# A change to a kernel

A Trainium2 kernel in Tile. Each change is traced through the code before it is run; then its result is given, and at the end why.

## The inputs

From the reference program:

~~~python
D_MODEL = 1024
BATCH = 1
SEQ = 2048
DEPTH = 2
CHUNK = 64
Q_BLOCK = 128
CONV_K = 4
EPS = 1e-6
GLA_HEADS = 4
GLA_DK = 64
GLA_DV = 128
GLA_QK = GLA_HEADS * GLA_DK
GLA_WIDTH = GLA_HEADS * GLA_DV
GLA_GATE_RANK = 16
GLA_GATE_TEMP = 16.0
DIFF_HEADS = 4
DIFF_DH = 64
DIFF_DV = 2 * DIFF_DH
DIFF_QK = DIFF_HEADS * 2 * DIFF_DH
DIFF_WIDTH = DIFF_HEADS * DIFF_DV
MIX_WIDTH = GLA_WIDTH + DIFF_WIDTH
GLA_CONV_WIDTH = 2 * GLA_QK + GLA_WIDTH
SPLIT_SIZES = (GLA_QK, GLA_QK, GLA_WIDTH, GLA_GATE_RANK, GLA_WIDTH,
               DIFF_QK, DIFF_QK, DIFF_WIDTH, DIFF_WIDTH)
IN_WIDTH = 2 * GLA_QK + 2 * GLA_WIDTH + GLA_GATE_RANK + 2 * DIFF_QK + 2 * DIFF_WIDTH
kernel_name = "hybrid_gla_diffattn_adaln_trunk"
_drawn_inputs = setup_inputs
def setup_inputs(seed: int = 0) -> dict:
    key = jax.random.key(seed)
    ks = jax.random.split(key, 18)
    f32 = jnp.float32
    L, D = DEPTH, D_MODEL
    n = lambda k, s, sc: (jax.random.normal(k, s, f32) * sc)
    return {
        "x": n(ks[0], (BATCH, SEQ, D), 1.0),
        "c": n(ks[1], (BATCH, D), 1.0),
        "w_ada": n(ks[2], (L, D, 3 * D), 0.5 * D ** -0.5),
        "b_ada": n(ks[3], (L, 3 * D), 0.02),
        "norm_g": 1.0 + n(ks[4], (L, D), 0.02),
        "w_in": n(ks[5], (L, D, IN_WIDTH), D ** -0.5),
        "conv_w": n(ks[6], (L, CONV_K, GLA_CONV_WIDTH), CONV_K ** -0.5),
        "w_gk": n(ks[7], (L, GLA_GATE_RANK, GLA_QK), GLA_GATE_RANK ** -0.5),
        "b_gk": n(ks[8], (L, GLA_QK), 0.1),
        "gla_norm_g": 1.0 + n(ks[9], (L, GLA_DV), 0.02),
        "qn_g": 1.0 + n(ks[10], (L, DIFF_DH), 0.02),
        "kn_g": 1.0 + n(ks[11], (L, DIFF_DH), 0.02),
        "lam_q1": n(ks[12], (L, DIFF_DH), 0.1),
        "lam_k1": n(ks[13], (L, DIFF_DH), 0.1),
        "lam_q2": n(ks[14], (L, DIFF_DH), 0.1),
        "lam_k2": n(ks[15], (L, DIFF_DH), 0.1),
        "diff_norm_g": 1.0 + n(ks[16], (L, DIFF_DV), 0.02),
        "w_out": n(ks[17], (L, MIX_WIDTH, D), MIX_WIDTH ** -0.5),
    }
def setup_inputs(seed=0):
    import zlib
    import numpy as np
    out = dict(_drawn_inputs(seed))
    spreads = {}
    factors = {'b_ada': 2.755,
     'norm_g': 8.0,
     'w_gk': 3.956,
     'b_gk': 8.0,
     'gla_norm_g': 8.0,
     'qn_g': 8.0,
     'kn_g': 8.0,
     'lam_q1': 8.0,
     'lam_k1': 8.0,
     'lam_q2': 8.0,
     'lam_k2': 8.0,
     'diff_norm_g': 8.0}
    for name, (base, spread) in spreads.items():
        noise = np.random.default_rng([zlib.crc32(name.encode()), seed]).standard_normal(out[name].shape)
        drawn = base * np.exp(spread * noise) if base else spread * noise
        out[name] = __import__('jax').numpy.asarray(drawn.astype(out[name].dtype))
    for name, factor in factors.items():
        out[name] = (out[name] * factor).astype(out[name].dtype)
    return out
~~~

## The kernel

This version passes the check below. Parts that the changes do not touch are left out, as marked.

~~~python
import math
from contextlib import ExitStack
import concourse.bass as bass
import concourse.tile as tile
from concourse import mybir
from concourse.masks import make_identity
from concourse._compat import with_exitstack
F32 = mybir.dt.float32
F32R = mybir.dt.float32r
BF16 = mybir.dt.bfloat16
AF = mybir.ActivationFunctionType
ALU = mybir.AluOpType
AX = mybir.AxisListType
PSUM = bass.MemoryType.PSUM
DRAM = bass.MemoryType.DRAM
P = 128
D = 1024
KT = D // P
UT = 512
TT = UT // P
CH = 64
EPS = 1e-6
NEG = -1e30
C_GQ, C_GV, C_GLR, C_GZ, C_D = 0, 512, 1024, 1040, 1552
@with_exitstack
def trunk_kernel(ctx, tc, x, c, w_ada, b_ada, norm_g, w_in, conv_w, w_gk, b_gk, gla_norm_g,
                 qn_g, kn_g, lam_q1, lam_k1, lam_q2, lam_k2, diff_norm_g, w_out, out):
    nc = tc.nc
    L = w_in.shape[0]
    S = x.shape[1]
    NU = S // UT
    xin, outf = x[0], out[0]
    pool = lambda name, bufs, **kw: ctx.enter_context(tc.tile_pool(name=name, bufs=bufs, **kw))
    cst = pool("cst", 1)
    p_h = pool("p_h", 1)
# ... lines 36 to 49 stand in the diff
    ps_s = pool("ps_s", 2, space=PSUM)
    ps_t = pool("ps_t", 1, space=PSUM)
    ps_o = pool("ps_o", 1, space=PSUM)
    dram = pool("dram", 1, space=DRAM)
    V, A, G, T = nc.vector, nc.scalar, nc.gpsimd, nc.tensor
    def acc():
        return ps_a.tile([P, 512], F32, tag="acc", name="acc")
    def sc():
        return ps_s.tile([P, 512], F32, tag="sc", name="sc")
    def tp():
        return ps_t.tile([P, 512], F32, tag="tp", name="tp")
    def po():
        return ps_o.tile([P, 512], F32, tag="po", name="po")
    def t2(shape=(P, 512), dt=F32):
        return p_t.tile(list(shape), dt, tag="t2", name="t2")
    ident = cst.tile([P, P], F32, name="ident")
    make_identity(nc, ident)
    ones = cst.tile([P, P], F32, name="ones")
    V.memset(ones, 1.0)
    mhalf = cst.tile([P, 16], F32, name="mhalf")
    V.memset(mhalf, -0.5)
    tri = cst.tile([P, P], F32, name="tri")
    G.memset(tri, 1.0 / 16.0)
    G.affine_select(out=tri, in_=tri, pattern=[[-1, P]], compare_op=ALU.is_gt, fill=0.0, base=0,
                    channel_multiplier=1)
    V.memset(tri[CH:P, 0:CH], 0.0)
    chk = cst.tile([P, 2], F32, name="chk")
    V.memset(chk, 0.0)
    V.memset(chk[0:CH, 0:1], 1.0 / 16.0)
    V.memset(chk[CH:P, 1:2], 1.0 / 16.0)
    mrow = cst.tile([1, P], BF16, name="mrow")
    V.memset(mrow, 0.0)
    V.memset(mrow[:, 0:CH], 1.0)
    mcol = cst.tile([1, CH], BF16, name="mcol")
    V.memset(mcol, NEG)
    R_C, R_N, R_B, R_CW = 0, 8, 8 + 8 * L, 8 + 24 * L
    R_GG, R_Q, R_K, R_DG = 8 + 56 * L, 8 + 57 * L, 8 + 58 * L, 8 + 59 * L
    NR = 8 + 60 * L
    rows = p_x.tile([P, P], F32, tag="x", name="rows")
# ... lines 89 to 91 left out
    nc.sync.dma_start(rows[R_N:R_N + 8 * L, :], norm_g.rearrange("l (k p) -> (l k) p", p=P))
    for l in range(L):
        nc.sync.dma_start(rows[R_B + 16 * l:R_B + 16 * l + 16, :],
                          b_ada[l, 0:2 * D].rearrange("(k p) -> k p", p=P))
    nc.sync.dma_start(rows[R_CW:R_CW + 32 * L, :], conv_w.rearrange("l j (k p) -> (l j k) p", p=P))
    nc.sync.dma_start(rows[R_GG:R_GG + L, :], gla_norm_g)
    for half in range(2):
        nc.sync.dma_start(rows[R_Q:R_Q + L, half * 64:half * 64 + 64], qn_g)
        nc.sync.dma_start(rows[R_K:R_K + L, half * 64:half * 64 + 64], kn_g)
    nc.sync.dma_start(rows[R_DG:R_DG + L, :], diff_norm_g)
    vec = cst.tile([P, P], F32, name="vec")
    vps = tp()
    T.transpose(vps[:, 0:P], rows, ident)
    V.tensor_copy(vec, vps[:, 0:P])
    cact = cst.tile([P, KT], F32, name="cact")
    A.activation(cact, vec[:, R_C:R_C + KT], AF.Tanh, scale=0.5)
    V.scalar_tensor_tensor(cact, cact, 1.0, vec[:, R_C:R_C + KT], op0=ALU.add, op1=ALU.mult)
    V.tensor_scalar(cact, cact, 0.5, None, op0=ALU.mult)
    class Layer:
        pass
    layers = []
    for l in range(L):
        y = Layer()
        y.lam_init = 0.8 - 0.6 * math.exp(-0.3 * l)
        y.G = cst.tile([P, 1], F32, name=f"G{l}")
        V.scalar_tensor_tensor(y.G, vec[:, R_Q + l:R_Q + l + 1], 0.125, vec[:, R_K + l:R_K + l + 1],
                               op0=ALU.mult, op1=ALU.mult)
        y.gg = cst.tile([P, 1], F32, name=f"gg{l}")
        V.tensor_scalar(y.gg, vec[:, R_GG + l:R_GG + l + 1], 0.5, None, op0=ALU.mult)
        y.dg = cst.tile([P, 1], F32, name=f"dg{l}")
        V.tensor_scalar(y.dg, vec[:, R_DG + l:R_DG + l + 1], 0.5 * (1.0 - y.lam_init), None, op0=ALU.mult)
        y.cw = lambda j, ct, l=l: vec[:, R_CW + 32 * l + 8 * j + ct:R_CW + 32 * l + 8 * j + ct + 1]
        lm = t2((P, 4, 64))
        for i, v_ in enumerate((lam_q1, lam_k1, lam_q2, lam_k2)):
            nc.sync.dma_start(lm[:, i, :], v_[l:l + 1, :].broadcast_to([P, 64]))
        V.tensor_tensor(lm[:, 0, :], lm[:, 0, :], lm[:, 1, :], op=ALU.mult)
        V.tensor_tensor(lm[:, 1, :], lm[:, 2, :], lm[:, 3, :], op=ALU.mult)
        l2 = p_sm.tile([P, 2], F32, tag="l2", name="l2", bufs=1)
        V.tensor_reduce(l2, lm[:, 0:2, :], axis=AX.X, op=ALU.add)
        A.activation(l2, l2, AF.Exp)
        y.nlam = cst.tile([P, 1], F32, name=f"nlam{l}")
        V.tensor_tensor(y.nlam, l2[:, 1:2], l2[:, 0:1], op=ALU.subtract)
        V.tensor_scalar(y.nlam, y.nlam, y.lam_init, None, op0=ALU.subtract)
        layers.append(y)
    def gate_weights(l):
        y = layers[l]
        y.wgk = cst.tile([33, 256], F32, tag="wgk", name=f"wgk{l}")
        nc.sync.dma_start(y.wgk[0:16, :], w_gk[l])
        nc.sync.dma_start(y.wgk[16:32, :], w_gk[l])
        nc.sync.dma_start(y.wgk[32:33, :], b_gk[l:l + 1, :])
        y.wglr = cst.tile([P, KT, 32], F32R, tag="wglr", name=f"wglr{l}")
        gr = t2((P, KT, 16))
# ... lines 144 to 184 stand in the diff
        A.copy(hi, raw)
        G.tensor_tensor(lo, raw, hi.bitcast(F32), op=ALU.subtract)
        return hi, lo
    def load_w(src, n=None):
        raw = p_raw.tile([P, 512], F32, tag="raw", name="raw")
# ... lines 190 to 199 stand in the diff
                t = 2 * pr + i
                xt = p_x.tile([P, D], F32, tag="x", name="xt")
                nc.sync.dma_start(xt, xsrc(u, t))
                ss = p_sm.tile([P, 1], F32, tag="xss", name="xss")
                junk = t2((P, D), BF16)
                A.activation(junk, xt, AF.Square, accum_out=ss)
                V.tensor_scalar(ss, ss, 1.0 / D, EPS, op0=ALU.mult, op1=ALU.add)
                rs = p_sm.tile([P, 1], F32, tag="xrs", name="xrs")
# ... lines 208 to 215 stand in the diff
                        T.transpose(ps[:, j * 256 + i * P:j * 256 + i * P + P], xs[i][:, k * P:(k + 1) * P], ident)
                hf = t2()
                for j in range(2):
                    k = 2 * kk + j
                    A.activation(hf[:, j * 256:j * 256 + 256], ps[:, j * 256:j * 256 + 256], AF.Identity,
                                 scale=y.A[:, k:k + 1], bias=y.B[:, k:k + 1])
                hi = hhi[:, 2 * kk:2 * kk + 2, pr * 256:pr * 256 + 256]
                lo = hlo[:, 2 * kk:2 * kk + 2, pr * 256:pr * 256 + 256]
# ... lines 224 to 259 stand in the diff
            V.memset(state["halo"], 0.0)
# ... lines 261 to 275 stand in the diff
                t = 2 * pr + i
                T.matmul(yp[:, i * 256:i * 256 + 256], gT[:, t * P:(t + 1) * P], y.wgk, start=True, stop=True)
            e1 = t2()
            A.activation(e1, yp, AF.Abs)
            A.activation(e1, e1, AF.Exp, scale=-1.0)
# ... lines 281 to 293 stand in the diff
                o_ = pair * 8 + 2 * t
# ... lines 295 to 336 stand in the diff
                up = sc()
                for hd in range(4):
                    hs = slice((hd % 2) * 64, (hd % 2) * 64 + 64)
                    T.matmul(up[hs, (hd // 2) * P:(hd // 2) * P + P], E[rs, t, hd * 64:hd * 64 + 64],
                             vN[rs, t, hd * P:(hd + 1) * P], start=True, stop=True)
                Sn = p_sm.tile([P, 2, P], F32, tag="S", name="S")
                for pair in range(2):
# ... lines 344 to 385 stand in the diff
        Vt = p_kv.tile([P, TT, P], F32, tag="V", name="Vt")
        qk = []
        for t in range(TT):
            sq = t2((P, 256))
            A.activation(sq, banks[t][:, 0:256], AF.Square)
            V.tensor_reduce(ss[:, t, :], sq.rearrange("p (a n) -> p a n", a=4), axis=AX.X, op=ALU.add)
            V.tensor_scalar(ss[:, t, :], ss[:, t, :], 1.0 / 64, EPS, op0=ALU.mult, op1=ALU.add)
# ... lines 393 to 403 stand in the diff
        for g in range(4):
            ps = tp()
            for t in range(TT):
                T.transpose(ps[:, t * P:(t + 1) * P], qk[t][:, g].rearrange("p a n -> p (a n)"), ident)
            if g < 2:
                A.activation(qh[:, g, :], ps, AF.Copy, scale=y.G)
                V.scalar_tensor_tensor(ql[:, g, :], ps, y.G, qh[:, g, :].bitcast(F32), op0=ALU.mult, op1=ALU.subtract)
# ... lines 411 to 423 stand in the diff
            nc.sync.dma_start(a.bitcast(F32), KD[j][hd])
            b = p_kv.tile([P, TT, P], F32, tag="V", name="Vj")
            nc.sync.dma_start(b, VD[j][hd])
            Ks.append(a)
            Vs.append(b)
# ... lines 429 to 462 stand in the diff
                for i in range(w):
# ... lines 464 to 472 stand in the diff
            V.scalar_tensor_tensor(ss[:, 1:2], ss[:, 0:1], 1.0 / P, r[:, 1:2], op0=ALU.mult, op1=ALU.add)
# ... lines 474 to 523 stand in the diff
    import numpy as _np
    import concourse.bacc as _bacc
    import concourse.tile as _tile
    from concourse import mybir as _mybir
    from concourse.bass_utils import run_bass_kernel_spmd as _run
    nc = _bacc.Bacc("TRN2", target_bir_lowering=False, num_devices=1, dynamic_dma_scratch_size=1024)
    arrays, args = {}, []
    for name in _INS:
        a = _np.ascontiguousarray(inputs[name])
        arrays[f"in_{name}_dram"] = a
        args.append(nc.dram_tensor(f"in_{name}_dram", a.shape, _mybir.dt.from_np(a.dtype), kind="ExternalInput").ap())
    shape = inputs['x'].shape
    args.append(nc.dram_tensor("out_0_dram", shape, _mybir.dt.float32, kind="ExternalOutput").ap())
    with _tile.TileContext(nc) as tc:
        trunk_kernel(tc, *args)
    r = _run(nc, [arrays], core_ids=[0])
    return r.results[0]["out_0_dram"]
~~~

## The check

Each version is built for the chip and then run in the instruction-level simulator with its race detector on. The run must end, and the outputs must be finite and agree with the reference within bounds. A version can fail by a data race, a semaphore race, a deadlock, NaN or inf, wrong values, a read of memory that it has not written, or a refusal by the build. The simulator fills memory that was never written with NaN and refuses most reads of bytes that still belong to an earlier tile. Tile gives a tile its slot at its first write; tiles of one tag take their slots in the order in which the code first writes them, while other ready work may be reordered; a deadlock over slots is found when the kernel is built.

## Change 1, to the kernel above

~~~diff
--- before.py
+++ after.py
@@ -36,14 +36,14 @@
     p_x = pool("p_x", 2)
     p_t = pool("p_t", 6)
     p_raw = pool("p_raw", 4)
-    p_w = pool("p_w", 4)
+    p_w = pool("p_w", 3)
     p_oT = pool("p_oT", 8)
     p_s = pool("p_s", 3)
-    p_at = pool("p_at", 3)
+    p_at = pool("p_at", 2)
     p_kv = pool("p_kv", 5)
-    p_q = pool("p_q", 3)
-    p_g = pool("p_g", 2)
-    p_r = pool("p_r", 3)
+    p_q = pool("p_q", 4)
+    p_o = pool("p_o", 1)
+    p_r = pool("p_r", 2)
     p_z = pool("p_z", 2)
     p_sm = pool("p_sm", 4)
     ps_a = pool("ps_a", 4, space=PSUM)
@@ -144,41 +144,86 @@
         nc.sync.dma_start(gr, w_in[l, :, C_GLR:C_GLR + 16].rearrange("(k p) n -> p k n", p=P))
         V.tensor_copy(y.wglr[:, :, 0:16], gr)
         V.tensor_tensor(y.wglr[:, :, 16:32], gr, y.wglr[:, :, 0:16].bitcast(F32), op=ALU.subtract)
-    def ada_part(l, part):
+    def ada_part(l, part, wait):
         y = layers[l]
-        am = p_x.tile([P, D], F32, tag="x", name="am")
-        for k in range(KT):
-            for hf in range(2):
+        if part < 2:
+            ps = None
+        else:
+            y.gate = cst.tile([P, D], F32, tag="gate", name=f"gate{l}")
+            nc.sync.dma_start(y.gate, b_ada[l:l + 1, 2 * D:3 * D].broadcast_to([P, D]))
+        sv = None
+        for hf in range(2):
+            am = p_x.tile([P, 512], F32, tag="am", name="am", bufs=1)
+            for k in range(KT):
                 wr = p_raw.tile([P, 512], F32, tag="raw", name="wr")
                 nc.sync.dma_start(wr, w_ada[l, k * P:(k + 1) * P, part * D + hf * 512:part * D + hf * 512 + 512])
-                sl = am[:, hf * 512:hf * 512 + 512]
                 if k == 0:
-                    V.tensor_scalar(sl, wr, cact[:, k:k + 1], None, op0=ALU.mult)
+                    V.tensor_scalar(am, wr, cact[:, k:k + 1], None, op0=ALU.mult)
                 else:
-                    V.scalar_tensor_tensor(sl, wr, cact[:, k:k + 1], sl, op0=ALU.mult, op1=ALU.add)
-        if part < 2:
+                    V.scalar_tensor_tensor(am, wr, cact[:, k:k + 1], am, op0=ALU.mult, op1=ALU.add)
+                yield ("pe", 0, wait)
             ps = tp()
-            for j in range(KT):
-                T.matmul(ps[:, 2 * j:2 * j + 1], am[:, j * P:(j + 1) * P], ones[:, 0:1], start=True, stop=True)
-            bv = vec[:, R_B + 16 * l + 8 * part:R_B + 16 * l + 8 * part + 8]
-            sv = cst.tile([P, KT], F32, name=f"mod{l}_{part}")
-            V.tensor_tensor(sv, ps[:, 0:16].rearrange("p (k o) -> p k o", o=2)[:, :, 0], bv, op=ALU.add)
-            if part == 0:
-                y.B = sv
+            if part < 2:
+                for j in range(4):
+                    T.matmul(ps[:, 2 * j:2 * j + 1], am[:, j * P:(j + 1) * P], ones[:, 0:1], start=True, stop=True)
+                c0 = R_B + 16 * l + 8 * part + 4 * hf
+                if hf == 0:
+                    sv = cst.tile([P, KT], F32, name=f"mod{l}_{part}")
+                V.tensor_tensor(sv[:, 4 * hf:4 * hf + 4], ps[:, 0:8].rearrange("p (k o) -> p k o", o=2)[:, :, 0],
+                                vec[:, c0:c0 + 4], op=ALU.add)
             else:
-                y.A = cst.tile([P, KT], F32, name=f"A{l}")
-                V.scalar_tensor_tensor(y.A, sv, 1.0, vec[:, R_N + 8 * l:R_N + 8 * l + 8],
-                                       op0=ALU.add, op1=ALU.mult)
-        else:
-            y.gate = cst.tile([P, D], F32, tag="gate", name=f"gate{l}")
-            br = p_x.tile([1, D], F32, tag="x", name="br")
-            nc.sync.dma_start(br, b_ada[l:l + 1, 2 * D:3 * D])
-            for hf in range(2):
-                ps = tp()
-                T.matmul(ps, ones, am[:, hf * 512:hf * 512 + 512], start=True, stop=False)
-                T.matmul(ps, ones[0:1, :], br[:, hf * 512:hf * 512 + 512], start=False, stop=True)
-                V.tensor_copy(y.gate[:, hf * 512:hf * 512 + 512], ps)
+                T.matmul(ps, ones, am, start=True, stop=True)
+                sl = y.gate[:, hf * 512:hf * 512 + 512]
+                V.tensor_tensor(sl, ps, sl, op=ALU.add)
+            yield ("pe", 0.9, 1.0)
+        if part == 0:
+            y.B = sv
+        elif part == 1:
+            y.A = cst.tile([P, KT], F32, name=f"A{l}")
+            V.scalar_tensor_tensor(y.A, sv, 1.0, vec[:, R_N + 8 * l:R_N + 8 * l + 8], op0=ALU.add, op1=ALU.mult)
+        done("ada", l, part)
     state = {}
+    events = {}
+    clock = [0.0]
+    def done(*ev):
+        events[ev] = clock[0]
+    def need(*ev, lag=0.0):
+        return ("need", ev, lag)
+    def pe(cost, wait=0.0):
+        return ("pe", cost, wait)
+    def run_streams(streams):
+        st = [dict(g=g, ready=0.0, need=None) for g in streams]
+        while st:
+            for e in st:
+                if e["need"] is not None:
+                    ev, lag = e["need"]
+                    if ev not in events or clock[0] < events[ev] + lag:
+                        continue
+                    e["need"] = None
+                if e["ready"] > clock[0]:
+                    continue
+                try:
+                    y = next(e["g"])
+                except StopIteration:
+                    st.remove(e)
+                    break
+                if y[0] == "need":
+                    e["need"] = (y[1], y[2])
+                else:
+                    clock[0] += y[1]
+                    e["ready"] = clock[0] + y[2]
+                break
+            else:
+                nxt = []
+                for e in st:
+                    if e["need"] is not None:
+                        ev, lag = e["need"]
+                        if ev in events:
+                            nxt.append(max(events[ev] + lag, e["ready"]))
+                    else:
+                        nxt.append(e["ready"])
+                assert nxt, [e["need"] for e in st]
+                clock[0] = max(min(nxt), clock[0]) + 1e-6
     def split_w(raw):
         hi = p_w.tile([P, 512], F32R, tag="whi", name="whi")
         lo = p_w.tile([P, 512], F32R, tag="wlo", name="wlo")
@@ -190,10 +235,14 @@
         dst = raw if n is None else raw.rearrange("p (g n) -> p g n", n=n)
         nc.sync.dma_start(dst, src)
         return raw
-    def prep(l, u, xsrc):
+    def silu2(dst, ps, shape=(P, 512)):
+        th = t2(shape)
+        A.activation(th, ps, AF.Tanh, scale=0.5)
+        V.scalar_tensor_tensor(dst, th, 1.0, ps, op0=ALU.add, op1=ALU.mult)
+    def prep_gen(l, u, xsrc):
         y = layers[l]
-        hhi = p_h.tile([P, KT, UT], F32R, tag="hhi", name="hhi")
-        hlo = p_h.tile([P, KT, UT], F32R, tag="hlo", name="hlo")
+        key = l * NU + u
+        yield need("ada", l, 1)
         for pr in range(TT // 2):
             xs = []
             for i in range(2):
@@ -208,8 +257,15 @@
                 G.tensor_tensor(rs, ss, mhalf[:, 0:1], op=ALU.pow)
                 V.tensor_scalar(xt, xt, rs, None, op0=ALU.mult)
                 xs.append(xt)
+            if pr == 0:
+                yield need("free_h", key)
+                state["hhi"] = p_h.tile([P, KT, UT], F32R, tag="hhi", name="hhi")
+                state["hlo"] = p_h.tile([P, KT, UT], F32R, tag="hlo", name="hlo")
+            else:
+                yield pe(0, 8)
+            hhi, hlo = state["hhi"], state["hlo"]
             for kk in range(KT // 2):
-                ps = sc()
+                ps = tp()
                 for j in range(2):
                     k = 2 * kk + j
                     for i in range(2):
@@ -224,36 +280,69 @@
                 hv = hf.rearrange("p (j n) -> p j n", j=2)
                 V.tensor_copy(hi, hv)
                 V.tensor_tensor(lo, hv, hi.bitcast(F32), op=ALU.subtract)
-        return hhi, hlo
-    def proj_T(l, col, h):
-        hhi, hlo = h
-        banks = [acc() for _ in range(4)]
+                yield pe(0.44, 1.2)
+        done("h", key)
+    def proj_T(l, col, banks):
+        hhi, hlo = state["hhi"], state["hlo"]
         for k in range(KT):
             hi, lo = split_w(load_w(w_in[l, k * P:(k + 1) * P, col:col + 512]))
             for j in range(4):
                 cs = slice(j * P, (j + 1) * P)
+                if k == 0:
+                    banks.append(acc())
                 T.matmul(banks[j], hi[:, cs], hhi[:, k, :], start=(k == 0), stop=False)
                 T.matmul(banks[j], hi[:, cs], hlo[:, k, :], start=False, stop=False)
                 T.matmul(banks[j], lo[:, cs], hhi[:, k, :], start=False, stop=(k == KT - 1))
-        return banks
-    def proj_N(load, h):
-        hhi, hlo = h
-        banks = [acc() for _ in range(TT)]
+                yield pe(0.65)
+    def mm3(bank, ahi, alo, hi, lo, first, last):
+        T.matmul(bank, ahi, hi, start=first, stop=False)
+        T.matmul(bank, ahi, lo, start=False, stop=False)
+        T.matmul(bank, alo, hi, start=False, stop=last)
+    def proj_N(load, banks):
+        hhi, hlo = state["hhi"], state["hlo"]
         for k in range(KT):
             hi, lo = split_w(load(k))
             for t in range(TT):
                 ts_ = slice(t * P, (t + 1) * P)
-                T.matmul(banks[t], hhi[:, k, ts_], hi, start=(k == 0), stop=False)
-                T.matmul(banks[t], hhi[:, k, ts_], lo, start=False, stop=False)
-                T.matmul(banks[t], hlo[:, k, ts_], hi, start=False, stop=(k == KT - 1))
-        return banks
-    def silu2(dst, ps, shape=(P, 512)):
-        th = t2(shape)
-        A.activation(th, ps, AF.Tanh, scale=0.5)
-        V.scalar_tensor_tensor(dst, th, 1.0, ps, op0=ALU.add, op1=ALU.mult)
-    def gla(l, u, h):
+                if k == 0:
+                    banks.append(acc())
+                mm3(banks[t], hhi[:, k, ts_], hlo[:, k, ts_], hi, lo, k == 0, k == KT - 1)
+                yield pe(0.65)
+    def to_oT(blocks, gain):
+        ps = tp()
+        for t in range(TT):
+            T.transpose(ps[:, t * P:(t + 1) * P], blocks[t], ident)
+        o2 = p_oT.tile([P, 2, UT], F32R, tag="oT", name="oT")
+        A.activation(o2[:, 0, :], ps, AF.Copy, scale=gain)
+        V.scalar_tensor_tensor(o2[:, 1, :], ps, gain, o2[:, 0, :].bitcast(F32), op0=ALU.mult, op1=ALU.subtract)
+        return o2
+    GL = {}
+    def conv_evac(l, u, grp, banks):
         y = layers[l]
-        hhi, hlo = h
+        halo = state["halo"]
+        res = []
+        for j in range(4):
+            ct = 4 * grp + j
+            ub = p_t.tile([P, UT + 4], F32, tag="ub", name="ub", bufs=2)
+            V.tensor_copy(ub[:, 0:3], halo[:, ct, :])
+            A.copy(ub[:, 3:3 + UT], banks[j])
+            V.tensor_copy(halo[:, ct, :], ub[:, UT:UT + 3])
+            cv = t2()
+            V.tensor_scalar(cv, ub[:, 0:UT], y.cw(0, ct), None, op0=ALU.mult)
+            for tap in range(1, 4):
+                V.scalar_tensor_tensor(cv, ub[:, tap:tap + UT], y.cw(tap, ct), cv, op0=ALU.mult, op1=ALU.add)
+            if ct < 2:
+                dst = GL["qT"][:, ct, :]
+            else:
+                dst = p_q.tile([P, UT], F32, tag="qk", name="uT", bufs=4)
+            silu2(dst, cv)
+            res.append(dst)
+        return res
+    def gla_gen(l, u):
+        y = layers[l]
+        key = l * NU + u
+        yield need("h", key, lag=2.0)
+        hhi, hlo = state["hhi"], state["hlo"]
         if u == 0:
             gate_weights(l)
             state["halo"] = cst.tile([P, 8, 3], F32, tag="halo", name=f"halo{l}")
@@ -261,15 +350,15 @@
             s0 = p_sm.tile([P, 2, P], F32, tag="S", name="S")
             V.memset(s0, 0.0)
             state["S"] = s0
-        halo = state["halo"]
         gps = po()
         for k in range(KT):
             T.matmul(gps[0:32, :], y.wglr[:, k, :], hhi[:, k, :], start=(k == 0), stop=False)
             T.matmul(gps[0:32, :], y.wglr[:, k, :], hlo[:, k, :], start=False, stop=(k == KT - 1))
-        gT = t2((33, 512))
+        gT = p_q.tile([33, 512], F32, tag="qk", name="gT", bufs=4)
         V.memset(gT[32:33, :], 1.0)
         V.tensor_copy(gT[0:32, :], gps[0:32, :])
-        la = p_g.tile([P, TT, 256], F32, tag="la", name="la", bufs=1)
+        yield pe(3.5, 1.5)
+        la = p_q.tile([P, TT, 256], F32, tag="q", name="la")
         for pr in range(2):
             yp = sc()
             for i in range(2):
@@ -281,13 +370,15 @@
             A.activation(e1, e1, AF.Ln, bias=1.0)
             V.scalar_tensor_tensor(la[:, 2 * pr:2 * pr + 2, :].rearrange("p a n -> p (a n)"), yp, 0.0, e1,
                                    op0=ALU.min, op1=ALU.subtract)
-        E = p_g.tile([P, TT, 256], F32, tag="E", name="E", bufs=1)
+        yield pe(1.8, 6.5)
+        E = p_q.tile([P, TT, 256], F32, tag="q", name="E")
         for pr in range(2):
             bp = sc()
             for i in range(2):
                 t = 2 * pr + i
                 T.matmul(bp[:, i * 256:i * 256 + 256], tri, la[:, t, :], start=True, stop=True)
             A.activation(E[:, 2 * pr:2 * pr + 2, :].rearrange("p a n -> p (a n)"), bp, AF.Exp)
+        yield pe(1.8)
         ap_ = tp()
         for pair in range(2):
             for t in range(TT):
@@ -295,42 +386,37 @@
                 T.matmul(ap_[:, o_:o_ + 2], la[:, t, pair * P:pair * P + P], chk, start=True, stop=True)
         a_sb = p_sm.tile([P, 2, 8], F32, tag="a_sb", name="a_sb", bufs=2)
         A.activation(a_sb.rearrange("p a n -> p (a n)"), ap_[:, 0:16], AF.Exp)
-        qT = p_g.tile([P, 2, UT], F32, tag="qT", name="qT", bufs=1)
+        GL["qT"] = p_q.tile([P, 2, UT], F32, tag="q", name="qT")
+        qT = GL["qT"]
+        yield pe(1.8)
+        done("gate", key)
+        yield need("conv", key, 0, lag=8.0)
+        cvs = GL["cv0"]
         vN = p_s.tile([P, TT, 512], F32, tag="s", name="vN")
-        for grp in range(2):
-            banks = proj_T(l, C_GQ + 512 * grp, h)
-            for j in range(4):
-                ct = 4 * grp + j
-                ub = p_t.tile([P, UT + 4], F32, tag="ub", name="ub", bufs=2)
-                V.tensor_copy(ub[:, 0:3], halo[:, ct, :])
-                A.copy(ub[:, 3:3 + UT], banks[j])
-                V.tensor_copy(halo[:, ct, :], ub[:, UT:UT + 3])
-                cv = t2()
-                V.tensor_scalar(cv, ub[:, 0:UT], y.cw(0, ct), None, op0=ALU.mult)
-                for tap in range(1, 4):
-                    V.scalar_tensor_tensor(cv, ub[:, tap:tap + UT], y.cw(tap, ct), cv, op0=ALU.mult, op1=ALU.add)
-                dst = qT[:, ct, :] if ct < 2 else t2()
-                silu2(dst, cv)
-                if ct < 2:
-                    continue
-                ps = tp()
-                for t in range(TT):
-                    T.transpose(ps[:, t * P:(t + 1) * P], dst[:, t * P:(t + 1) * P], ident)
-                pv = ps.rearrange("p (t n) -> p t n", t=TT)
-                if ct < 4:
-                    ek = E[:, :, (ct - 2) * P:(ct - 1) * P]
-                    V.tensor_tensor(ek, pv, ek, op=ALU.mult)
-                else:
-                    A.copy(vN[:, :, (ct - 4) * P:(ct - 3) * P], pv)
-        banks = proj_N(lambda k: load_w(w_in[l, k * P:(k + 1) * P, C_GZ:C_GZ + 512]), h)
-        sz = p_s.tile([P, TT, 512], F32, tag="s", name="szg")
-        for t in range(TT):
-            silu2(sz[:, t, :], banks[t])
+        def tr(src):
+            ps = tp()
+            for t in range(TT):
+                T.transpose(ps[:, t * P:(t + 1) * P], src[:, t * P:(t + 1) * P], ident)
+            return ps.rearrange("p (t n) -> p t n", t=TT)
+        for j in range(2):
+            pv = tr(cvs[2 + j])
+            ek = E[:, :, j * P:(j + 1) * P]
+            V.tensor_tensor(ek, pv, ek, op=ALU.mult)
+            yield pe(0.44, 3.0)
+        done("ktr", key)
+        yield need("conv", key, 1, lag=5.0)
+        cvs = GL["cv1"]
+        for j in range(4):
+            pv = tr(cvs[j])
+            A.copy(vN[:, :, j * P:(j + 1) * P], pv)
+            yield pe(0.44, 3.0)
+        done("vtr", key)
         Sp = state["S"]
         ss = p_sm.tile([P, TT, 4], F32, tag="gss", name="gss", bufs=2)
         wv = p_sm.tile([P, TT, 4], F32, tag="gw", name="gw", bufs=2)
+        osb = p_o.tile([P, TT, 512], F32, tag="osb", name="osb")
         for t in range(TT):
-            ops_ = [po(), sc()]
+            ops_ = [po(), tp()]
             for par in range(2):
                 cidx = 2 * t + par
                 rs = slice(par * CH, par * CH + CH)
@@ -344,42 +430,38 @@
                     V.scalar_tensor_tensor(Sn[:, pair, :], Sp[:, pair, :], a_sb[:, pair, cidx:cidx + 1],
                                            up[:, pair * P:pair * P + P], op0=ALU.mult, op1=ALU.add)
                 Sp = Sn
+                yield pe(0.87, 0.9)
                 for hd in range(4):
                     hs = slice((hd % 2) * 64, (hd % 2) * 64 + 64)
-                    T.matmul(ops_[hd % 2][rs, (hd // 2) * P:(hd // 2 + 1) * P], qT[hs, hd // 2, cidx * CH:cidx * CH + CH],
-                             Sp[hs, hd // 2, :], start=True, stop=True)
+                    T.matmul(ops_[hd % 2][rs, (hd // 2) * P:(hd // 2 + 1) * P],
+                             qT[hs, hd // 2, cidx * CH:cidx * CH + CH], Sp[hs, hd // 2, :], start=True, stop=True)
+                yield pe(0.87)
             sq = t2()
             for i in range(2):
                 A.activation(sq[:, i * 256:i * 256 + 256], ops_[i][:, 0:256], AF.Square)
             V.tensor_reduce(ss[:, t, :], sq.rearrange("p (a n) -> p a n", a=4), axis=AX.X, op=ALU.add)
             V.tensor_scalar(ss[:, t, :], ss[:, t, :], 1.0 / P, 4096.0 * EPS, op0=ALU.mult, op1=ALU.add)
             G.tensor_tensor(wv[:, t, :], ss[:, t, :], mhalf[:, 0:4], op=ALU.pow)
-            for hd in range(4):
-                zs = sz[:, t, hd * P:(hd + 1) * P]
-                pi = 2 * (hd % 2) + hd // 2
-                V.scalar_tensor_tensor(zs, ops_[hd % 2][:, (hd // 2) * P:(hd // 2 + 1) * P], wv[:, t, pi:pi + 1], zs,
-                                       op0=ALU.mult, op1=ALU.mult)
+            for i in range(2):
+                V.tensor_tensor(osb[:, t, :].rearrange("p (a b n) -> p b a n", b=2, n=P)[:, i],
+                                ops_[i][:, 0:256].rearrange("p (a n) -> p a n", n=P),
+                                wv[:, t, 2 * i:2 * i + 2].unsqueeze(2).to_broadcast([P, 2, P]), op=ALU.mult)
+            yield pe(0, 3.0)
         state["S"] = Sp
-        oT = []
+        GL["osb"] = osb
+        done("scan", key)
+        yield need("gz", key, lag=3.0)
         for hd in range(4):
-            oT.append(to_oT([sz[:, t, hd * P:(hd + 1) * P] for t in range(TT)], y.gg))
-        return oT
-    def to_oT(blocks, gain):
-        ps = tp()
-        for t in range(TT):
-            T.transpose(ps[:, t * P:(t + 1) * P], blocks[t], ident)
-        o2 = p_oT.tile([P, 2, UT], F32R, tag="oT", name="oT")
-        A.activation(o2[:, 0, :], ps, AF.Copy, scale=gain)
-        V.scalar_tensor_tensor(o2[:, 1, :], ps, gain, o2[:, 0, :].bitcast(F32), op0=ALU.mult, op1=ALU.subtract)
-        return o2
+            oTs[key, hd] = to_oT([osb[:, t, hd * P:(hd + 1) * P] for t in range(TT)], y.gg)
+            yield pe(0.44, 1.5)
+        done("oT", key, 0)
     KD = [[dram.tile([P, 2, UT], F32, name=f"kd{u}_{h}") for h in range(4)] for u in range(NU - 1)]
     VD = [[dram.tile([P, TT, P], F32, name=f"vd{u}_{h}") for h in range(4)] for u in range(NU - 1)]
-    def diff_proj(l, u, hd, h):
-        y = layers[l]
-        def ld(k):
-            src = w_in[l, k * P:(k + 1) * P, C_D:C_D + 2048].rearrange("p (g n) -> p g n", n=512)
-            return load_w(src[:, :, hd * P:hd * P + P], n=P)
-        banks = proj_N(ld, h)
+    XD = [dram.tile([UT, D], F32, name=f"xd{u}") for u in range(NU)]
+    oTs = {}
+    HD = {}
+    def head_evac(l, u, hd, banks):
+        key = l * NU + u
         ss = p_sm.tile([P, TT, 4], F32, tag="qss", name="qss", bufs=2)
         rq = p_sm.tile([P, TT, 4], F32, tag="rq", name="rq", bufs=2)
         sz = p_z.tile([P, TT, P], F32, tag="z", name="z")
@@ -393,11 +475,17 @@
             G.tensor_tensor(rq[:, t, :], ss[:, t, :], mhalf[:, 0:4], op=ALU.pow)
             A.copy(Vt[:, t, :], banks[t][:, 256:384])
             silu2(sz[:, t, :], banks[t][:, 384:512], (P, P))
-            n = t2((P, 4, 2, 64))
+            n = p_q.tile([P, 4, 2, 64], F32, tag="qk", name="qk", bufs=4)
             V.tensor_tensor(n, banks[t][:, 0:256].rearrange("p (a n) -> p a n", a=4).unsqueeze(2)
                             .to_broadcast([P, 4, 2, 64]),
                             rq[:, t, :].unsqueeze(2).unsqueeze(3).to_broadcast([P, 4, 2, 64]), op=ALU.mult)
             qk.append(n)
+        HD[key, hd] = (qk, Vt, sz)
+    def attn_gen(l, u, hd):
+        y = layers[l]
+        key = l * NU + u
+        yield need("hev", key, hd, lag=9.0)
+        qk, Vt, sz = HD.pop((key, hd))
         qh = p_q.tile([P, 2, UT], F32R, tag="q", name="qh")
         ql = p_q.tile([P, 2, UT], F32R, tag="q", name="ql")
         Kt = p_kv.tile([P, 2, UT], F32R, tag="K", name="Kt")
@@ -411,13 +499,11 @@
             else:
                 A.copy(Kt[:, g - 2, :], ps)
                 V.tensor_tensor(Kt[64:128, g - 2, :], ps[64:128, :], Kt[64:128, g - 2, :].bitcast(F32), op=ALU.subtract)
+            yield pe(0.44, 1.5)
+        done("qkT", key, hd)
         if u < NU - 1:
             nc.sync.dma_start(KD[u][hd], Kt.bitcast(F32))
             nc.sync.dma_start(VD[u][hd], Vt)
-        return qh, ql, Kt, Vt, sz
-    def diff_attn(l, u, hd, tiles):
-        y = layers[l]
-        qh, ql, Kt, Vt, sz = tiles
         Ks, Vs = [], []
         for j in range(u):
             a = p_kv.tile([P, 2, UT], F32R, tag="K", name="Kj")
@@ -429,34 +515,52 @@
         Ks.append(Kt)
         Vs.append(Vt)
         ops_ = po()
-        for qt in range(TT):
+        q_s, q_l, q_t = {}, {}, {}
+        def scores(qt, m):
             nk = u * UT + (qt + 1) * P
             qs = slice(qt * P, qt * P + P)
-            ls = p_sm.tile([P, 2], F32, tag="ls", name="ls")
-            s2 = []
-            for m in range(2):
-                s = p_s.tile([P, S], F32, tag="s", name="s")
-                mx = p_sm.tile([P, 4], F32, tag="mx", name="mx")
-                for j in range(u + 1):
-                    n = UT if j < u else (qt + 1) * P
-                    ps = sc()
-                    T.matmul(ps[:, 0:n], qh[:, m, qs], Ks[j][:, m, 0:n], start=True, stop=False)
-                    T.matmul(ps[:, 0:n], ql[:, m, qs], Ks[j][:, m, 0:n], start=False, stop=(j < u))
-                    if j == u:
-                        T.matmul(ps[:, n - CH:n], mrow, mcol, start=False, stop=True)
-                    V.tensor_scalar(s[:, j * UT:j * UT + n], ps[:, 0:n], -1.0, None if j == 0 else mx[:, j - 1:j],
-                                    op0=ALU.mult, op1=ALU.min, accum_out=mx[:, j:j + 1])
-                A.activation(s[:, 0:nk], s[:, 0:nk], AF.Exp, scale=-1.0, bias=mx[:, u:u + 1],
-                             accum_out=ls[:, m:m + 1])
-                s2.append(s)
-            r = p_sm.tile([P, 2], F32, tag="r", name="r")
-            V.reciprocal(r[:, 0:1], ls[:, 1:2])
-            V.scalar_tensor_tensor(r[:, 0:1], r[:, 0:1], y.nlam, ls[:, 0:1], op0=ALU.mult, op1=ALU.mult)
-            V.scalar_tensor_tensor(r[:, 1:2], ls[:, 0:1], EPS, ls[:, 0:1], op0=ALU.mult, op1=ALU.mult)
-            at = s2[0]
-            V.scalar_tensor_tensor(at[:, 0:nk], s2[1][:, 0:nk], r[:, 0:1], at[:, 0:nk], op0=ALU.mult, op1=ALU.add)
+            if m == 0:
+                q_l[qt] = p_sm.tile([P, 2], F32, tag="ls", name="ls")
+            ls = q_l[qt]
+            s = p_s.tile([P, S], F32, tag="s", name="s")
+            mx = p_sm.tile([P, 4], F32, tag="mx", name="mx")
+            for j in range(u + 1):
+                n = UT if j < u else (qt + 1) * P
+                ps = sc()
+                T.matmul(ps[:, 0:n], qh[:, m, qs], Ks[j][:, m, 0:n], start=True, stop=False)
+                T.matmul(ps[:, 0:n], ql[:, m, qs], Ks[j][:, m, 0:n], start=False, stop=(j < u))
+                if j == u:
+                    T.matmul(ps[:, n - CH:n], mrow, mcol, start=False, stop=True)
+                V.tensor_scalar(s[:, j * UT:j * UT + n], ps[:, 0:n], -1.0, None if j == 0 else mx[:, j - 1:j],
+                                op0=ALU.mult, op1=ALU.min, accum_out=mx[:, j:j + 1])
+                yield pe(max(n * 0.00085, 0.22), 0.2)
+            A.activation(s[:, 0:nk], s[:, 0:nk], AF.Exp, scale=-1.0, bias=mx[:, u:u + 1],
+                         accum_out=ls[:, m:m + 1])
+            q_s[qt, m] = s
+            if m == 1:
+                r = p_sm.tile([P, 2], F32, tag="r", name="r")
+                V.reciprocal(r[:, 0:1], ls[:, 1:2])
+                V.scalar_tensor_tensor(r[:, 0:1], r[:, 0:1], y.nlam, ls[:, 0:1], op0=ALU.mult, op1=ALU.mult)
+                V.scalar_tensor_tensor(r[:, 1:2], ls[:, 0:1], EPS, ls[:, 0:1], op0=ALU.mult, op1=ALU.mult)
+                at, b = q_s.pop((qt, 0)), q_s.pop((qt, 1))
+                for c0 in range(0, nk, 512):
+                    c1 = min(nk, c0 + 512)
+                    V.scalar_tensor_tensor(at[:, c0:c1], b[:, c0:c1], r[:, 0:1], at[:, c0:c1],
+                                           op0=ALU.mult, op1=ALU.add)
+                q_t[qt] = (at, r, clock[0] + 0.6 + 0.00083 * nk + 0.4 + 0.5 + 0.8)
+        def pv(qt):
+            at, r, t0 = q_t.pop(qt)
+            nk = u * UT + (qt + 1) * P
+            qs = slice(qt * P, qt * P + P)
             nb = nk // P
             o_ = ops_[:, qs]
+            if t0 > clock[0]:
+                yield pe(0, t0 - clock[0])
+            prev = None
+            def mmv(g0, w, aT):
+                for i in range(w):
+                    T.matmul(o_, aT[:, i * P:(i + 1) * P], Vs[g0 // 4][:, i, :],
+                             start=(g0 + i == 0), stop=(g0 + i == nb - 1))
             for g0 in range(0, nb, 4):
                 w = min(4, nb - g0)
                 ps = tp()
@@ -464,9 +568,15 @@
                     T.transpose(ps[:, i * P:(i + 1) * P], at[:, (g0 + i) * P:(g0 + i + 1) * P], ident)
                 aT = p_at.tile([P, 512], F32, tag="aT", name="aT")
                 A.copy(aT[:, 0:w * P], ps[:, 0:w * P])
-                for i in range(w):
-                    T.matmul(o_, aT[:, i * P:(i + 1) * P], Vs[g0 // 4][:, i, :],
-                             start=(g0 + i == 0), stop=(g0 + i == nb - 1))
+                yield pe(0.11 * w, 0 if prev else 0.9)
+                if prev:
+                    mmv(*prev)
+                    yield pe(0.22 * prev[1], 0.2)
+                prev = (g0, w, aT)
+            if nb > 4:
+                yield pe(0, 0.7)
+            mmv(*prev)
+            yield pe(0.22 * prev[1])
             junk = t2((P, P))
             ss = p_sm.tile([P, 2], F32, tag="oss", name="oss")
             A.activation(junk, o_, AF.Square, accum_out=ss[:, 0:1])
@@ -474,50 +584,129 @@
             wq = p_sm.tile([P, 1], F32, tag="wq", name="wq")
             G.tensor_tensor(wq, ss[:, 1:2], mhalf[:, 0:1], op=ALU.pow)
             V.scalar_tensor_tensor(sz[:, qt, :], o_, wq, sz[:, qt, :], op0=ALU.mult, op1=ALU.mult)
-        return to_oT([sz[:, t, :] for t in range(TT)], y.dg)
-    XD = [dram.tile([UT, D], F32, name=f"xd{u}") for u in range(NU)]
-    def out_proj(l, u, oT, xsrc, xdst):
-        y = layers[l]
-        for hf in range(2):
-            cs = slice(hf * 512, hf * 512 + 512)
-            banks = [acc() for _ in range(TT)]
-            for k in range(KT):
-                raw = load_w(w_out[l, k * P:(k + 1) * P, cs])
-                G.tensor_tensor(raw, raw, y.gate[:, cs], op=ALU.mult)
-                hi, lo = split_w(raw)
-                for t in range(TT):
-                    ts_ = slice(t * P, (t + 1) * P)
-                    T.matmul(banks[t], oT[k][:, 0, ts_], hi, start=(k == 0), stop=False)
-                    T.matmul(banks[t], oT[k][:, 0, ts_], lo, start=False, stop=False)
-                    T.matmul(banks[t], oT[k][:, 1, ts_], hi, start=False, stop=(k == KT - 1))
-            for t in range(TT):
-                rt = p_r.tile([P, 512], F32, tag="res", name="res")
-                nc.sync.dma_start(rt, xsrc(u, t)[:, cs])
-                V.tensor_tensor(rt, banks[t], rt, op=ALU.add)
-                nc.sync.dma_start(xdst(u, t)[:, cs], rt)
+        seq = [(qt, m) for qt in range(TT) for m in range(2)]
+        order = [("s", 0), ("s", 1), ("s", 2)]
+        for qt in range(TT):
+            order.append(("c", qt))
+            for x_ in (2 * qt + 3, 2 * qt + 4):
+                if x_ < 2 * TT:
+                    order.append(("s", x_))
+        for k_, i in order:
+            if k_ == "s":
+                yield from scores(*seq[i])
+            else:
+                yield from pv(i)
+        yield pe(0, 3.5)
+        oTs[key, 4 + hd] = to_oT([sz[:, t, :] for t in range(TT)], y.dg)
+        yield pe(0.44)
+        done("oT", key, 4 + hd)
+        done("attn", key, hd)
     def src_in(u, t):
         return xin[u * UT + t * P:u * UT + (t + 1) * P, :]
     def src_d(u, t):
         return XD[u][t * P:(t + 1) * P, :]
     def dst_out(u, t):
         return outf[u * UT + t * P:u * UT + (t + 1) * P, :]
-    ada_part(0, 0)
-    ada_part(0, 1)
-    for l in range(L):
-        xs = src_in if l == 0 else src_d
-        xd = dst_out if l == L - 1 else src_d
-        for u in range(NU):
-            h = prep(l, u, xs)
-            if u == 0:
-                ada_part(l, 2)
-            oT = gla(l, u, h)
-            if u == NU - 1 and l + 1 < L:
-                ada_part(l + 1, 0)
-                ada_part(l + 1, 1)
-            for hd in range(4):
-                tiles = diff_proj(l, u, hd, h)
-                oT.append(diff_attn(l, u, hd, tiles))
-            out_proj(l, u, oT, xs, xd)
+    def io(l):
+        return (src_in if l == 0 else src_d), (dst_out if l == L - 1 else src_d)
+    def dense_gen(l, u):
+        y = layers[l]
+        key = l * NU + u
+        yield need("h", key, lag=2.0)
+        for grp in range(2):
+            banks = []
+            yield from proj_T(l, C_GQ + 512 * grp, banks)
+            if grp == 0:
+                yield need("gate", key)
+            else:
+                yield need("ktr", key)
+            GL[f"cv{grp}"] = conv_evac(l, u, grp, banks)
+            done("conv", key, grp)
+        for hd in range(4):
+            def ld(k, hd=hd):
+                src = w_in[l, k * P:(k + 1) * P, C_D:C_D + 2048].rearrange("p (g n) -> p g n", n=512)
+                return load_w(src[:, :, hd * P:hd * P + P], n=P)
+            banks = []
+            yield from proj_N(ld, banks)
+            if hd == 0:
+                yield need("vtr", key)
+            else:
+                yield need("qkT", key, hd - 1)
+            if hd >= 2:
+                yield need("attn", key, hd - 2)
+            head_evac(l, u, hd, banks)
+            done("hev", key, hd)
+        banks = []
+        yield from proj_N(lambda k: load_w(w_in[l, k * P:(k + 1) * P, C_GZ:C_GZ + 512]), banks)
+        done("free_h", key + 1)
+        osb = GL["osb"]
+        for t in range(TT):
+            sz = t2()
+            silu2(sz, banks[t])
+            G.tensor_tensor(osb[:, t, :], osb[:, t, :], sz, op=ALU.mult)
+        done("gz", key)
+        xsrc, xdst = io(l)
+        for hf in range(2):
+            cs = slice(hf * 512, hf * 512 + 512)
+            banks = []
+            for n_, k in enumerate((4, 5, 6, 0, 1, 2, 3, 7)):
+                if n_ == 0 and hf == 0:
+                    yield need("ada", l, 2)
+                yield need("oT", key, 0 if k < 4 else k, lag=0.8)
+                raw = load_w(w_out[l, k * P:(k + 1) * P, cs])
+                G.tensor_tensor(raw, raw, y.gate[:, cs], op=ALU.mult)
+                hi, lo = split_w(raw)
+                oT = oTs[key, k]
+                for t in range(TT):
+                    ts_ = slice(t * P, (t + 1) * P)
+                    if n_ == 0:
+                        banks.append(acc())
+                    mm3(banks[t], oT[:, 0, ts_], oT[:, 1, ts_], hi, lo, n_ == 0, n_ == KT - 1)
+                    yield pe(0.65)
+            for t in range(TT):
+                rt = p_r.tile([P, 512], F32, tag="res", name="res")
+                nc.sync.dma_start(rt, xsrc(u, t)[:, cs])
+                V.tensor_tensor(rt, banks[t], rt, op=ALU.add)
+                nc.sync.dma_start(xdst(u, t)[:, cs], rt)
+        done("x", key)
+    def chain(*gens):
+        for g in gens:
+            yield from g
+    def attn_stream():
+        for l in range(L):
+            for u in range(NU):
+                yield need("scan", l * NU + u)
+                for hd in range(4):
+                    yield from attn_gen(l, u, hd)
+    def gla_stream():
+        for l in range(L):
+            for u in range(NU):
+                yield from gla_gen(l, u)
+    def prep_stream():
+        for l in range(L):
+            for u in range(NU):
+                if l > 0:
+                    yield need("x", (l - 1) * NU + u)
+                yield from prep_gen(l, u, io(l)[0])
+    def dense_stream():
+        for l in range(L):
+            for u in range(NU):
+                yield from dense_gen(l, u)
+    def ada_stream():
+        yield need("h", 0)
+        yield from ada_part(0, 2, 0.0)
+        for l in range(1, L):
+            yield need("h", (l - 1) * NU + max(NU - 3, 0))
+            yield from ada_part(l, 0, 4.0)
+            yield from ada_part(l, 1, 4.0)
+            yield need("x", l * NU - 1)
+            yield from ada_part(l, 2, 1.0)
+    done("free_h", 0)
+    with tc.manual_schedule(engines={mybir.EngineType.PE}):
+        for part in range(2):
+            for _ in ada_part(0, part, 0.0):
+                pass
+        run_streams([attn_stream(), gla_stream(), prep_stream(), ada_stream(), dense_stream()])
 _INS = ['x', 'c', 'w_ada', 'b_ada', 'norm_g', 'w_in', 'conv_w', 'w_gk', 'b_gk', 'gla_norm_g', 'qn_g', 'kn_g',
         'lam_q1', 'lam_k1', 'lam_q2', 'lam_k2', 'diff_norm_g', 'w_out']
 def kernel(**inputs):
~~~

### Trace

1. Hunks in order.
 - Pools: `p_w` 4→3, `p_at` 3→2, `p_q` 3→4, `p_g` dropped, `p_o` added, `p_r` 3→2.
 - `ada_part` becomes a generator with a half-width `am` (own tag, one slot); `gate` is preloaded with `b_ada`.
 - `run_streams`, `need`, `done`, `pe`: a Python clock that only decides emission order.
 - `prep_gen`: transposes go to `tp()`; waits on `free_h`.
 - `proj_T`, `proj_N`: banks taken one at a time, yield after each.
 - `conv_evac`, `gla_gen`: `gT` and `uT` move to tag `qk` (4 slots), `la`/`E`/`qT` to tag `q` (4); scan outputs go to `[po(), tp()]`, then `osb`.
 - `head_evac`, `attn_gen`: the normalised q/k tiles `n` take tag `qk`; `ops_ = po()` lives across yields.
 - `dense_gen` and five streams run under `tc.manual_schedule(engines={mybir.EngineType.PE})`.

2. Values. `gate` = `b_ada` broadcast plus `ones`ᵀ·`am`: the same sum as the old two matmuls. In `osb` the split `(a b n)` gives head 2a+b, and `[:, i]` selects b=i, matching `ops_[hd % 2]` and column block `hd // 2`; `wv` index 2i+a matches the old `pi`. The gating by `sz` moves after the norm, a plain product. Closed.

3. Operands. `G.tensor_tensor(osb…, sz…)` and `G.tensor_tensor(raw, raw, y.gate…)` touch only SBUF; the Trainium skill bars GpSimd from PSUM only. The `wv` product has one PSUM input. Closed.

4. Names. `GL["qT"]` is set before `done("gate")`, and `conv_evac` for group 0 follows `need("gate", key)`. `cv0`/`cv1` follow `conv` events, `HD` follows `hev`, and `osb` is made before `scan`, which precedes any attention and so the gz block. `oTs` follow `oT` events. Closed.

5. Slot criterion. PE is held to emission order, and tiles of a tag take slots in code order. If the tiles of a tag live at each emission point fit its slots, the earliest unexecuted instruction can always run. If they do not fit, and the slot is freed only by a PE instruction that stands behind one needing the new tile, there is a cycle. The tags below are tested this way.

6. `acc`: every bank set's evacuation is emitted before the next `acc()`; fits 4. `s`: order s0,s1,s2,c0,s3,s4,c1 keeps at most three; `vN` is dead before attention starts. `q`: `la` dies at the `ap_` matmuls, before `qT` is written, so `E`, `qT`, `qh`, `ql` make 4, or `la`, `E`, `qh`, `ql` make 4. `z`: head 2 waits for `attn` 0. `V`: three `Vj`, own `Vt`, next `Vt` make 5. All close.

7. `tp`, one slot. Scan holds it across yields. Could ada or prep ask meanwhile? `prep_gen` for key+1 waits for `free_h`, which comes after `head_evac` 3, after `attn` 1, after `scan`. Ada parts for layer 1 begin at h(1) and take about 24 clock units, while scan 1 needs two projections (about 42) after dense 0 ends. Closes by the clock only.

8. `po`, one slot, has users `gps` (gla), `ops_` (scan) and `ops_` (attention). `gla_gen(key+1)` is gated only by `need("h", key, lag=2.0)`. h(key+1) follows `done("free_h", key + 1)`, emitted after the gz projection, when heads 2 and 3 may still be in attention. No event orders `gps = po()` against attention's `ops_`.

9. `qk`, four slots. `head_evac` 3 writes four `n` tiles after `need("attn", key, 1)`. Each `g` step of `attn_gen` 3 transposes from all four `qk[t]`, so all four live until g=3, which is after `attn` 2 ends. `gT` of key+1 takes the same tag. If it is emitted in that interval, five tiles share four slots. Does the clock prevent this?

10. Clock for l=0, u=3, with `attn_gen` 2 starting at 0. Four transposes at 0.44+1.5 give `qkT` 2 at about 7.8; `head_evac` 3 and the gz projection begin at about 8.3. Gz has 32 steps of 0.65. Each score step waits 0.2, so dense fits one step per score.
 - s0, s1, s2: 12 dense steps, clock about 20.4.
 - c0 (nb=13): waits 0.9, 0.2×3, 0.7 admit 7 more, clock about 29.
 - s3, s4: 27 steps, clock about 37.5.
 - c1: 32 steps reached at about 45. `free_h` for key 4 is at about 45.5.

11. Prep for key 4: four steps of 0.44+1.2, `pe(0, 8)`, four more steps, with some contention: h(4) at about 69.5, `gps` and `gT` at about 71.7. Their `x` and `ada` needs were met earlier.

12. Attention 2 meanwhile: c1 ends about 47; s5 and s6, shared with prep and eight out-projection steps, end about 55; c2 ends about 62; s7 about 64.6. Then `t0` adds 0.6+1.7+1.7, so c3 begins near 68.6, and its last `mmv` is emitted near 75. After that come `pe(0, 3.5)`, `to_oT`, and head 3's g=0 near 80, g=3 near 86.

13. Following `po`: attention's `ops_` is first written in c0 and last read after c3's last `mmv` (about 75). `gps` is emitted near 71.7, inside that span. Its first matmul needs the only `po` slot; the slot's release needs PE matmuls of c3 that stand later in the PE order. That is a cycle.

14. Could the hand timing be off by the 3.5 units of step 13? If `gps` slid past c3 into the gap before head 3's c0, `po` would close. `gT` then remains: the `yp` matmul that reads `gT` comes about 5 units after `gps`, near 77 to 82, still before g=3 near 86, whose transposes free the `n` slots. `gT` waits for `n`, `yp` waits for `gT`, and g=3 stands behind `yp` on PE. Only a slip of roughly nine units avoids both.

15. Other units. At u=2, `free_h` comes near 42.5, `gps` near 68.5 in the gap after c3 (about 63.5), `yp` near 73.5, and g=3 near 76 once the 3.5 of `gps` is inserted: a narrower version of the `qk` cycle. At u=1, `gps` near 64 falls just before head 3's c0 near 66, after g=3; that appears to close.

16. Races: the added work is ordered by Tile's tracked tile accesses, and evacuations are emitted before reuse, so no unordered pair is seen. SPACE: no total is formed.

17. Weighing. Values, operands and names close. What does not close is slot use under fixed PE order: `po` (one slot) and `qk` (four slots) are shared between gla of the next unit and attention of the current one, separated only by modelled time; at u=3 the modelled order puts `gps` and `yp` ahead of the work that frees their slots. Forecast: a slot deadlock found at build. The remaining doubt is the hand-run clock.

Verdict before the run: it deadlocks (chance of passing: 33 in 100).

### Result

The version deadlocked.

~~~text
DeadlockException: Deadlock detected!
Tile halo1_13273 (needed by I-13274, InstMemset from kernel.py::349) is waiting for a slot of tag 'halo' of pool 'cst' (bufs=1); all of that tag's slots are held by halo0_555.
Tile res_3291 (needed by I-3292, InstDMACopy from kernel.py::668) is waiting for a slot of tag 'res' (without tag= or offset=, a tile's tag is its name) of pool 'p_r' (bufs=2); all of that tag's slots are held by res_3283, res_3287.
Tile wgk1_13264 (needed by I-13265, InstDMACopy from kernel.py::139) is waiting for a slot of tag 'wgk' of pool 'cst' (bufs=1); all of that tag's slots are held by wgk0_546.
Tile gate1_14118 (needed by I-14119, InstDMACopy from kernel.py::153) is waiting for a slot of tag 'gate' of pool 'cst' (bufs=1); all of that tag's slots are held by gate0_488.
Tile ub_3678 (needed by I-3679, InstTensorCopy from kernel.py::327) is waiting for a slot of tag 'ub' (without tag= or offset=, a tile's tag is its name) of pool 'p_t' (bufs=2); all of that tag's slots are held by ub_3654, ub_3666.
Tile xt_6022 (needed by I-6023, InstDMACopy from kernel.py::251) is waiting for a slot of tag 'x' of pool 'p_x' (bufs=2); all of that tag's slots are held by xt_3091, xt_3100.
Tile po_3139 (needed by I-3140, InstMatmult from kernel.py::355) is waiting for a slot of tag 'po' (without tag= or offset=, a tile's tag is its name) of pool 'ps_o' (bufs=1); all of that tag's slots are held by po_2890.
Tile wr_3395 (needed by I-3396, InstDMACopy from kernel.py::159) is waiting for a slot of tag 'raw' of pool 'p_raw' (bufs=4); all of that tag's slots are held by raw_3325, raw_3344, raw_3366, raw_3385.
Tile whi_3328 (needed by I-3330, InstTensorCopy from kernel.py::230) is waiting for a slot of tag 'whi' (without tag= or offset=, a tile's tag is its name) of pool 'p_w' (bufs=3); all of that tag's slots are held by whi_3123, whi_3267, whi_3302.
If the tiles on a line above must be live at the same time, raise bufs= for their tag or give some of them another tag.
[cut]
~~~

## Trying a fix

Steps 8 and 13 found it. The message shows it a unit earlier: po_3139 (I-3140, line 355) is unit 1's `gps`, and po_2890 is unit 0 attention's `ops_`, freed by later PE work. Waiting for the previous unit's head 3 also closes step 9's `qk` overlap. The message is cut.

~~~diff
--- before.py
+++ after.py
@@ -343,4 +343,6 @@
         key = l * NU + u
         yield need("h", key, lag=2.0)
+        if key > 0:
+            yield need("attn", key - 1, 3)
         hhi, hlo = state["hhi"], state["hlo"]
         if u == 0:
~~~

Every reader of attention's `ops_` and of the four `n` tiles is now emitted before `gps` and `gT`. The wait cannot close an emission cycle: the previous `dense_gen` already needs head 3's `oT` before the next unit's projections. `hhi` stays until `gate`. The scan's `tp` is still kept from layer 1's ada parts only by the clock, with a wide margin. Values hidden behind the deadlock, races and the space total remain the risk. Chance of passing: 80 in 100.

The patched version deadlocked.

~~~text
DeadlockException: Deadlock detected!
Tile halo1_13849 (needed by I-13850, InstMemset from kernel.py::351) is waiting for a slot of tag 'halo' of pool 'cst' (bufs=1); all of that tag's slots are held by halo0_555.
Tile wgk1_13840 (needed by I-13841, InstDMACopy from kernel.py::139) is waiting for a slot of tag 'wgk' of pool 'cst' (bufs=1); all of that tag's slots are held by wgk0_546.
Tile gate1_14118 (needed by I-14119, InstDMACopy from kernel.py::153) is waiting for a slot of tag 'gate' of pool 'cst' (bufs=1); all of that tag's slots are held by gate0_488.
Tile xt_6022 (needed by I-6023, InstDMACopy from kernel.py::251) is waiting for a slot of tag 'x' of pool 'p_x' (bufs=2); all of that tag's slots are held by xt_3091, xt_3100.
[cut]
~~~

### A second try, on top of the first

The `po` wait is no longer among the printed lines; a second deadlock that it hid now shows. The list is cut before the line at fault. xt_3091 and xt_3100 are unit 2's first pair, stuck until its `prep_gen` transposes, so PE stops before those. In unit 1, `ops_ = [po(), tp()]` keeps the only `tp` slot over the yields of `gla_gen`. `ada_part` yields inside its k loop: a half takes 8 waits of 4 plus 1.9, about 34 units, and parts 0 and 1 of layer 1 about 136, not step 7's 24. Scan 1 falls inside that. The change's `ps = tp()` in `ada_part` then puts a matmul before the scan work that frees the slot. A slot never kept over a yield would repair this: every `sc()` user evacuates within its step.

~~~diff
--- before.py
+++ after.py
@@ -163,5 +163,5 @@
                     V.scalar_tensor_tensor(am, wr, cact[:, k:k + 1], am, op0=ALU.mult, op1=ALU.add)
                 yield ("pe", 0, wait)
-            ps = tp()
+            ps = sc()
             if part < 2:
                 for j in range(4):
~~~

With `sc`, `ada_part` can fall anywhere in a scan, since its evacuation is emitted before its next yield, and both tags have tiles of one shape. The remaining `tp` users are kept from the scan by events: `free_h` for prep, `scan` and `attn` for attention. The other tags recount within their slots, `am` included. Left are faults never reached so far, in values, races or space, and a cause inferred from a cut list. Chance of passing: 85 in 100.

The patched version passed the check.

Both deadlocks are gone, and the check passes; the patched version was not run on a chip. The second line was not run without the first. The first try's "with a wide margin" was false: 32 waits of 4.0 reach scan 1. Its "a unit earlier" is wrong too: the ids put the first deadlock between unit 0's attention and unit 1's `gps`, three units before the u=3 of step 13. "The change's `ps = tp()`" is inexact: the diff leaves that line unmarked and adds the yields. Given up is overlap of the next unit's gates with head 3. Moving only `gps` to `sc()` would leave `gT`.

## Why change 1 failed

The deciding rule comes from the check's statement on slots and from the code: under fixed PE order, a tile that lives over a yield holds its slot, and another stream's PE work emitted in between must not need that slot. An event, a spare slot of the tag, or a tag that no other stream asks for in between ensures this; modelled time alone ensures it only if the clock happens to order the streams so.

On `po`, `need("h", key, lag=2.0)` gave `gps` no event after attention's last read. In the kernel before the change, `gla` was called after every `diff_attn` of the previous unit, and PE was not held to emission order.

On `tp`, the scan's second output tile lives over yields, and only modelled time kept the `ps` of `ada_part` out. Before the change the scan took `[po(), sc()]`, and each `ada_part` call ran whole, before or after `gla`. A tag whose tiles are all written and evacuated within one step, as `sc` is, needs no event. The printed part of the list for the second deadlock names no wait on `tp`; that cause is recounted from the code, and the passing run bears it out.

On a chip. The build stops while the instructions are being ordered, so no program exists and nothing reaches a chip.

The trace in hindsight. Steps 8 and 13 found the first deadlock, though the trace placed it at u=3; step 15 added u=2 and u=1 but did not work u=0, where the ids put it. Step 7 saw the second hazard and closed it on a false count: `yield ("pe", 0, wait)` stands inside the loop over `k`, so parts 0 and 1 of layer 1 wait 4.0 thirty-two times and take about 135 clock units, not 24. The clock does not close `tp`. The `qk` overlap of steps 9 and 14 was not named in the printed messages; the patched version lacks it, because `gT` now follows `attn` of head 3. The hand-run clock of steps 10 to 14 was not tested by any run.

To carry over. When a change interleaves generator streams under a fixed PE order, check every tag that has a tile living over a yield and that another stream also uses. Either its slots hold all the tiles that can be live at once, or an explicit event, not modelled time, puts the last use of one tile before the first write of the tile that needs its slot. Do this for the first unit as well as the last, and where a clock is counted after all, read from the indentation which loop each yield stands in.
